# A change to a kernel

A Trainium2 kernel in Tile. Each change is traced through the code before it is run; then its result is given, and at the end why.

## The inputs

From the reference program:

~~~python
D_MODEL = 1024
BATCH = 1
SEQ = 256
DEPTH = 1
CHUNK = 64
EPS = 1e-6
GLA_HEADS = 4
GLA_DK = 128
GLA_DV = 128
GLA_LOWRANK = 16
GLA_TAU = 16.0
GLA_QK = GLA_HEADS * GLA_DK
GLA_V = GLA_HEADS * GLA_DV
SGU_GROUPS = 4
SGU_GROUP_DIM = 128
SGU_BLOCK = 128
SGU_W = SGU_GROUPS * SGU_GROUP_DIM
PEER_HEADS = 8
PEER_DKEY = 256
PEER_NKEYS = 128
PEER_TOPK = 16
PEER_EXPERTS = PEER_NKEYS * PEER_NKEYS
PEER_TOKEN_BLOCK = 128
IN_COLS = (GLA_QK, GLA_QK, GLA_V, GLA_V, GLA_LOWRANK, SGU_W, SGU_W, D_MODEL, D_MODEL)
IN_WIDTH = sum(IN_COLS)
GRID_W = 64
CTX_LEN = 256
RET_HEADS = 4
RET_DK = 256
RET_DV = 512
RET_CHUNK = 128
FOURIER_GROUPS = 4
FOURIER_DG = 256
D_FF = 2816
ROPE_BASE = 10000.0
N_MOD = 9
RET_QK = RET_HEADS * RET_DK
RET_V = RET_HEADS * RET_DV
FOURIER_W = FOURIER_GROUPS * FOURIER_DG
IN_COLS_2 = 2 * RET_QK + 2 * RET_V + FOURIER_W + 2 * D_MODEL
_drawn_inputs = setup_inputs
def setup_inputs(seed=0):
    out = dict(first_inputs(seed))
    for name, value in second_inputs(seed + 1).items():
        if name != "x":
            out[name + "_2"] = value
    return out
def setup_inputs(seed=0):
    import zlib
    import numpy as np
    out = dict(_drawn_inputs(seed))
    spreads = {}
    factors = {'gla_norm_g': 3.865,
     'sgu_ln_g': 6.014,
     'sgu_ln_b': 6.093,
     'sgu_b': 3.85,
     'final_g': 2.771,
     'c_ctx_2': 3.789,
     'b_ada_2': 3.154,
     'norm_ffn1_2': 8.0,
     'norm_mix_2': 8.0,
     'ret_gn_w_2': 25.823,
     'norm_ffn2_2': 31.095,
     'norm_final_2': 8.103}
    for name, (base, spread) in spreads.items():
        noise = np.random.default_rng([zlib.crc32(name.encode()), seed]).standard_normal(out[name].shape)
        drawn = base * np.exp(spread * noise) if base else spread * noise
        out[name] = __import__('jax').numpy.asarray(drawn.astype(out[name].dtype))
    for name, factor in factors.items():
        out[name] = (out[name] * factor).astype(out[name].dtype)
    return out
~~~

## The kernel

This version passes the check below. Parts that the changes do not touch are left out, as marked.

~~~python
from contextlib import ExitStack
import numpy as np
import concourse.bacc as _bacc
import concourse.bass as bass
import concourse.tile as _tile
from concourse import mybir
from concourse._compat import with_exitstack
from concourse.bass_utils import run_bass_kernel_spmd as _run
F32 = mybir.dt.float32
F32R = mybir.dt.float32r
F16 = mybir.dt.float16
U16 = mybir.dt.uint16
# ... lines 13 to 16 left out
P = 128
T = 256
D = 1024
KD = D // P
EPS = 1e-6
NEG = -3.0e38
NFF = 22
GSCALE = 16384.0
RAW = 3
# ... lines 26 to 32 stand in the diff
VOFF = {}
_o = 0
for _n, _w in VEC:
    VOFF[_n] = _o
    _o += _w
NVEC = _o
ROW = [("sgu_ln_g", 512), ("sgu_ln_b", 512), ("sgu_b", 512), ("decay", 8)]
class Emit:
    def __init__(self, nc, raw, split, ahead_raw, ahead_split):
# ... lines 42 to 44 left out
        self.late, self.soon = [], []
    def later(self, fn, n=0):
        self.late.append([n, fn])
    def late_now(self, fn):
        fn()
    def now(self):
        fs, self.soon = self.soon, []
# ... lines 52 to 58 left out
    def flush(self):
# ... lines 60 to 63 left out
    def run(self, items, begin=None):
        nc = self.nc
        units = [a for it in items if it[0] == "w" for a in (it[1] if isinstance(it[1], list) else [it[1]])]
        rows = [it[1] for it in items if it[0] == "r"]
        raws, splits, rowt = {}, {}, {}
        nd = ns = up = nr = ur = 0
        def fetch():
# ... lines 71 to 79 left out
            while ns < len(units) and ns < min(up + self.ahead_split, nd):
                r = raws.pop(ns)
# ... lines 82 to 89 left out
        for kind, ap, fn in items:
# ... lines 91 to 93 left out
            elif kind == "r":
                fn(rowt.pop(ur))
                ur += 1
            elif isinstance(ap, list):
                fn([splits.pop(up + n) for n in range(len(ap))])
# ... lines 99 to 102 left out
            else:
                fn(*splits.pop(up))
# ... lines 105 to 119 left out
def merge(main, fill, first=0, every=1.0):
    out, k, acc = [], 0, 0.0
    n = 0
    for it in main:
        out.append(it)
        if it[0] == "e":
            continue
        n += 1
        if n <= first:
            continue
        acc += every
        while acc >= 1.0 and k < len(fill):
            out.append(fill[k])
# ... lines 133 to 135 left out
def over(a, at, last, b):
    at = {n: list(x) for n, x in at.items()}
    total, done = sum(c for c, _ in b), 0.0
    for c, x in b:
        done += c
        at.setdefault(min(last, int(last * done / total)), []).extend(x)
    out = []
    for i, it in enumerate(a):
        out += at.pop(i, []) + [it]
    assert not at, at.keys()
    return out
def spread(a, b):
    out, j = [], 0
    for i, it in enumerate(a):
# ... lines 150 to 153 left out
        out.append(it)
    return out
@with_exitstack
def body(ctx, tc, I, out):
    nc = tc.nc
    act, dve, pe, pool = nc.scalar, nc.vector, nc.tensor, nc.gpsimd
    const = ctx.enter_context(tc.tile_pool(name="const", bufs=1))
    rawp = ctx.enter_context(tc.tile_pool(name="rawp", bufs=RAW))
    splp = ctx.enter_context(tc.tile_pool(name="splp", bufs=3))
    npool = ctx.enter_context(tc.tile_pool(name="npool", bufs=1))
    psA = ctx.enter_context(tc.tile_pool(name="psA", bufs=4, space=PSUM))
    psB = ctx.enter_context(tc.tile_pool(name="psB", bufs=4, space=PSUM))
    ctx.enter_context(tc.manual_schedule())
    em = Emit(nc, rawp, splp, RAW, 3)
# ... lines 168 to 177 left out
        act.activation(out=dummy, in_=one, func=func)
    vec = const.tile([P, NVEC], F32, name="vec")
    modx = const.tile([P, 72], F32, name="modx")
    modc = const.tile([P, 40], F32, name="modc")
    def V(name):
        w = dict(VEC)[name]
        return vec[:, VOFF[name]:VOFF[name] + w]
    Sx = ExitStack()
# ... lines 186 to 192 stand in the diff
        pe.matmul(o, whi, xlo, start=False, stop=False)
        pe.matmul(o, wlo, xhi, start=False, stop=stop)
    NSCR = {"pa": 6, "pb": 3, "pd": 4}
    def scr(wk, shape=(P, 512)):
        return wk.tile(list(shape), F32, name="scr", tag="scr", bufs=NSCR[wk.name])
    def ones_sum(qs, bank=bankB):
        ps = bank()
        for j, q in enumerate(qs):
# ... lines 201 to 206 left out
    def rstd_of(ps, n, width, wk):
        r = scr(wk)[:, :width]
        act.activation(out=r, in_=ps[:, :width], func=AF.Sqrt, bias=eps[:, 0:1], scale=1.0 / n)
        r2 = scr(wk)[:, :width]
        dve.reciprocal(out=r2, in_=r)
        return r2
    def parts(x, gain, y, wk, ready=None, pairs=range(4)):
        qs = []
        def his(*ps):
            for p in ps or pairs:
                for d in (2 * p + 1, 2 * p):
                    if ready is not None:
                        ready(d)
                    act.activation(out=y[0][:, d, 0:T], in_=x[:, d, :], func=AF.Identity, scale=gain[:, d:d + 1])
# ... lines 221 to 225 left out
        def squares():
            for p in pairs:
                qs.append(scr(wk))
                act.activation(out=qs[-1], in_=x[:, 2 * p:2 * p + 2, :].rearrange("p a t -> p (a t)"), func=AF.Square)
        return his, lows, squares, qs
    def parts_of(x, gain, y, wk, ready, then=None):
        his, lows, squares, qs = parts(x, gain, y, wk, ready)
# ... lines 233 to 248 left out
    def late_norm(x, r, gain, n, of, when, shift=None, lag=1):
        def f(d):
            hi, lo = n()
            t = of(d)
# ... lines 253 to 266 left out
    def shift_parts(c0, y):
        sh = modx[:, c0:c0 + 8].unsqueeze(2).to_broadcast([P, KD, 2])
        act.copy(y[0][:, :, T:T + 2], sh)
        dve.tensor_tensor(out=y[1][:, :, T:T + 2], in0=sh, in1=y[0][:, :, T:T + 2], op=ALU.subtract)
    def root(ps, scale=1.0 / D, bias=None):
        r = npool.tile([P, T], F32, name="rr", tag="rr", bufs=1)
        act.activation(out=r, in_=ps[:, :T], func=AF.Sqrt, bias=(eps if bias is None else bias)[:, 0:1], scale=scale)
# ... lines 274 to 287 left out
        lo = pl.tile([P, KD, full], F32R, name=tag + "lo", tag=tag + "lo")
# ... lines 289 to 294 left out
    def split_half(src, hi, lo):
        act.activation(out=hi, in_=src, func=AF.Copy, scale=0.5)
        dve.scalar_tensor_tensor(out=lo, in0=src, scalar=0.5, in1=hi, op0=ALU.mult, op1=ALU.subtract)
    def chunks(o, hi, lo, x, width, order=range(KD)):
# ... lines 299 to 302 left out
    def fm(ap, x, evac, bank=bankB):
        def fn(hi, lo):
            ps = bank()
            chunks(ps[:, :T], hi, lo, x(), T)
            em.later(lambda: evac(ps))
        return ("w", ap, fn)
    def tm(aps, xs, evac, bank):
        box = {}
        items = []
        for u in range(4):
            def fn(hi, lo, u=u):
                if u == 0:
                    box["ps"] = [[bank() for _ in range(2)] for _ in xs]
                for kk in range(2):
                    k = 2 * u + kk
                    sl = slice(kk * 512, kk * 512 + 512)
                    for i, x in enumerate(xs):
                        xh, xl = x()
                        for t in range(2):
                            ts = slice(t * P, t * P + P)
                            o = box["ps"][i][t]
                            pe.matmul(o, xh[:, k, ts], hi[:, sl], start=k == 0, stop=False)
                            pe.matmul(o, xh[:, k, ts], lo[:, sl], start=False, stop=False)
                            pe.matmul(o, xl[:, k, ts], hi[:, sl], start=False, stop=k == KD - 1)
                if u == 3:
                    for i in range(len(xs)):
                        for t in range(2):
                            em.later(lambda i=i, t=t: evac(i, t, box["ps"][i][t]))
            items.append(("w", aps[u], fn))
        return items
    class Acc:
        def __init__(self, bank=bankA):
            self.b, self.bank = None, bank
        def step(self, hi, lo, xh, xl, first, last):
            if first:
                self.b = [self.bank() for _ in range(4)]
            for d in range(KD):
                sl = slice(d * P, d * P + P)
                o = self.b[d // 2][:, (d % 2) * T:(d % 2) * T + T]
                mm3(o, hi[:, sl], lo[:, sl], xh, xl, first and d % 2 == 0, last and d % 2 == 1)
# ... lines 343 to 355 left out
    def ffn(w13, w2, y, nx, wk, done, rest, early, ctx=None, mc=None):
        acc = Acc()
        hold = {}
        items = []
        def gate_c(j):
            ps = hold.pop(("c", j))
# ... lines 362 to 365 left out
        def gate(j):
            pa_, pb_ = hold.pop(("ps", j, 0)), hold.pop(("ps", j, 1))
            both = ctx is not None and j >= early
            if j < early:
# ... lines 370 to 398 left out
        def bank(j, half):
            if ctx is None:
                return bankA() if j == 2 else bankB()
            return bankA() if j == half == 1 else bankB()
        def up0(sp):
            if ctx is not None:
                c = hold["c", 0] = bankB()
                for n, (hi, lo) in enumerate(sp):
# ... lines 407 to 412 left out
        def up(j, half):
            def fn(hi, lo):
                ps = hold["ps", j, half] = bank(j, half)
                if j >= early:
                    w = T if ctx is None else 2 * T
                    chunks(ps[:, :w], hi, lo, nx(), w)
                else:
                    if ctx is not None:
                        if half == 1:
                            hold["c", j] = bankA()
                        chunks(hold["c", j][:, half * T:half * T + T], hi, lo, ctx(), T)
                    chunks(ps[:, :T + 2], hi, lo, y(), T + 2)
                if half == 0:
                    if j < early and ctx is not None:
# ... lines 427 to 429 left out
        def down(j):
            def fn(hi, lo):
                mh, ml = hold.pop(("m", j))
                acc.step(hi, lo, mh, ml, j == 0, j == NFF - 1)
                f = hold.pop(("low", j + 2), None)
                if f is not None and ctx is None and j + 2 == NFF - 1:
                    em.soon.append(f)
                elif f is not None:
# ... lines 438 to 445 left out
        for j in range(1, NFF):
            items.append(("w", w13[NFF + j], up(j, 1)))
            items.append(("w", w13[j], up(j, 0)))
            if ctx is not None and j > 1:
                items.append(("w", w2[j - 2], down(j - 2)))
            elif 2 < j < NFF - 1:
                for n in (0, 1) if j == 3 else (j - 2,):
                    items.append(("w", w2[n], down(n)))
        for n in range(NFF - 2 if ctx is not None else NFF - 3, NFF):
            items.append(("w", w2[n], down(n)))
# ... lines 456 to 459 left out
    pa = A.enter_context(tc.tile_pool(name="pa", bufs=1))
    hst = A.enter_context(tc.tile_pool(name="hst0", bufs=1))
    x0 = hst.tile([P, KD, T], F32, name="x0")
    nc.sync.dma_start(out=x0[:, 0:4, :], in_=I["x"][:, 0:4, :])
    act.dma_start(out=vec, in_=I["vec"])
# ... lines 465 to 470 left out
    def load_cs(queue, *ns):
        for n in ns or range(2):
            queue.dma_start(out=K["cs"][n], in_=I["cc"][n].partition_broadcast(P))
    def silu_cs():
# ... lines 475 to 480 left out
    iota = state.tile([P, P, 4], F16, name="iota")
    pool.iota(iota, pattern=[[1, P], [0, 4]], base=0, channel_multiplier=0, allow_small_or_imprecise_dtypes=True)
# ... lines 483 to 486 left out
    starts = state.tile([P, 16], F16, name="starts")
    dve.memset(starts[:, 0:1], 0.0)
    pool.iota(starts[:, 1:4], pattern=[[8, 3]], base=16, channel_multiplier=0, allow_small_or_imprecise_dtypes=True)
    pool.iota(starts[:, 4:8], pattern=[[4, 4]], base=40, channel_multiplier=0, allow_small_or_imprecise_dtypes=True)
    pool.iota(starts[:, 8:16], pattern=[[1, 8]], base=56, channel_multiplier=0, allow_small_or_imprecise_dtypes=True)
# ... lines 492 to 502 left out
    pool.dma_start(out=wgu, in_=I["wgu"])
# ... lines 504 to 506 left out
    def load_rest():
        for nm in rows:
            nc.sync.dma_start(out=rows[nm], in_=I[nm].partition_broadcast(P))
        nc.sync.dma_start(out=wsT, in_=I["wsT"])
        for n in range(2):
            nc.sync.dma_start(out=kT[n], in_=I[("k1", "k2")[n]])
    n1 = npair(npool, "n")
    def begin(fetch):
        his, lows, squares, S["q"] = parts(x0, V("norm1_g"), Y1(), pa)
        em.ahead_raw, em.ahead_split = 1, 0
        fetch()
        nc.sync.dma_start(out=x0[:, 4:8, :], in_=I["x"][:, 4:8, :])
        em.ahead_raw = RAW
# ... lines 520 to 525 left out
        em.ahead_split = 3
        em.later(lambda: (squares(), qsum(S["q"])))
        em.later(norm1, 2)
    def norm1():
        S["r"] = root(ones_sum(S["q"][:1], bankA))
        dve.reciprocal(out=S["r"], in_=S["r"])
        late_norm(x0, S["r"], V("norm1_g"), lambda: n1, lambda d: scr(pa)[:, :T], [0, 0, 1, 1, 2, 2, 3, 3])
# ... lines 533 to 535 left out
    pool.dma_start(out=dr, in_=I["decay"].partition_broadcast(P))
# ... lines 537 to 571 left out
    def ev_act(dst, func, scale=1.0):
        def f(j):
            def g(ps):
                act.activation(out=dst[:, j, :], in_=ps[:, :T], func=func, scale=scale)
# ... lines 576 to 581 left out
    def gla_z():
# ... lines 583 to 585 left out
        def exps():
            m, a = [], []
            for t in range(2):
                m.append(scr(pa))
                dve.tensor_scalar(out=m[t], in0=b[t], scalar1=0.0, scalar2=None, op0=ALU.min)
                a.append(scr(pa))
# ... lines 592 to 604 left out
    def gla_k(t):
        def f():
            ps = bankB()
            pe.matmul(ps, maskL, la[:, t, :], start=True, stop=True)
            def g():
                e = scr(pa)
# ... lines 611 to 615 left out
        ps = bankB()
# ... lines 617 to 640 left out
    def gla_o(p):
        def f():
# ... lines 643 to 649 left out
            sq = scr(pa)
# ... lines 651 to 656 left out
    def gla_n():
        ps = bankB()
# ... lines 659 to 662 left out
        def g():
            r = pa.tile([P, 8], F32, name="gr")
            act.activation(out=r, in_=ps[:, 0:8], func=AF.Sqrt, bias=eps[:, 0:1], scale=1.0 / 128)
            sgu_sd()
            table(AF.Gelu_apprx_tanh)
# ... lines 668 to 670 left out
    def gla_r(p):
        def f():
            dg = scr(pa, (P, 4, P))
# ... lines 674 to 676 left out
            def g():
                S["gb", p] = bankA()
                pe.matmul(S["gb", p], ones, dg.rearrange("p n t -> p (n t)"), start=True, stop=True)
            em.later(g, 1)
        return ("e", None, f)
    def gla_y(p):
        def f():
            o, r = S["go", p][0], S["gb", p]
# ... lines 685 to 705 left out
    def sgu_ln(t):
        def f():
            mv, sd = S["mv", t], S["sd", t]
            dve.reciprocal(out=sd[:, 1:2], in_=sd[:, 0:1])
            n = scr(pa)
            dve.scalar_tensor_tensor(out=mv[:, 1:2], in0=mv[:, 0:1], scalar=-1.0, in1=sd[:, 1:2],
                                     op0=ALU.mult, op1=ALU.mult)
            act.activation(out=n, in_=gsv[:, t, :], func=AF.Identity, scale=sd[:, 1:2], bias=mv[:, 1:2])
# ... lines 714 to 716 left out
    def sgu_mix(p):
        def f():
# ... lines 719 to 724 left out
            def h():
                m = scr(pa, (P, 2, 2, P))
                bs = rows["sgu_b"].rearrange("p (g i) -> p g i", g=4)[:, 2 * p:2 * p + 2, :]
                dve.tensor_tensor(out=m, in0=ps.rearrange("p (g b i) -> p g b i", g=2, b=2),
                                  in1=bs.unsqueeze(2).to_broadcast([P, 2, 2, P]), op=ALU.add)
# ... lines 730 to 734 left out
    def ev_gelu_tm(i, t, ps):
        act.activation(out=gsv[:, t, :], in_=ps, func=AF.Gelu_apprx_tanh)
    w1 = I["w1"]
    evsu = ev_act(gsu, AF.Gelu_apprx_tanh)
    evga, evgb = ev_act(sga, AF.Tanh, 0.5), ev_act(sgb, AF.Tanh, 0.5)
    def first_unit(hi, lo):
        ps, (yh, yl) = bankA(), Y1()
# ... lines 742 to 754 left out
    units += tm(w1[13:17], [X1], ev_gelu_tm, bankA) + [fm(w1[17 + j], X1, evsu(j)) for j in range(4)]
    units += [fm(w1[25 + j], X1, evga(j)) for j in range(8)] + [fm(w1[33 + j], X1, evgb(j)) for j in range(8)]
    mh = pa.tile([P, KD, T], F32R, name="mh")
    ml = pa.tile([P, KD, T], F32R, name="ml")
    def branch(u, y, is_b):
        def fn(hi, lo):
# ... lines 761 to 767 left out
            ps3 = ps.rearrange("p (a t) -> p a t", a=2)
            def g():
                if is_b:
                    dve.scalar_tensor_tensor(out=sgb[:, j2, :], in0=sgb[:, j2, :], scalar=1.0, in1=ps3,
                                             op0=ALU.add, op1=ALU.mult)
                else:
                    t = scr(pa, (P, 2, T))
                    dve.scalar_tensor_tensor(out=t, in0=sga[:, j2, :], scalar=1.0, in1=ps3,
# ... lines 776 to 780 left out
    wb = [("w", I["wb"][u], branch(u, yb, True)) for u in range(4)]
    units += wb + [("w", I["wa"][u], branch(u, ya, False)) for u in range(4)]
# ... lines 783 to 795 left out
    def norm2():
        S["r"] = root(ones_sum(S["q"][:1]))
        table(AF.Gelu_apprx_tanh)
        dve.reciprocal(out=S["r"], in_=S["r"])
        hT["n2"] = npair(npool, "n")
        late_norm(hres, S["r"], V("norm2_g"), X2, lambda d: hres[:, d, :], [0, 0, 0, 0, 0, 1, 1, 1])
    units += [("w", I["wo"][k], wout(k)) for k in range(KD)]
    E = lambda f: ("e", None, f)
    def first_rows():
        em.rows(lambda n: pa.tile([P, 1024], F32, name="row", tag="row", bufs=2), 2, len(ADA_A))
    at = {3: [E(lambda: load_cs(act, 0))], 5: [E(lambda: load_cs(act, 1))], 7: [E(load_rest)], 9: [E(silu_cs)],
          10: [E(gla_z)], 12: [E(first_rows)], 15: [gla_k(1), gla_k(0)], 18: [E(gla_dec)],
          20: [E(mask_w), gla_kv(0)], 21: [gla_kv(1)], 22: [gla_kv(2)], 23: [gla_kv(3)],
          26: [E(sgu_st), gla_o(0), gla_o(1)], 29: [E(gla_n)], 30: [sgu_ln(0)], 31: [sgu_ln(1)], 33: [gla_r(0)],
          34: [sgu_mix(0), sgu_mix(1)], 37: [gla_r(1)], 39: [gla_y(0)], 42: [gla_y(1)]}
    def ada(j):
        def fn(raw):
            def dot(dst, w):
                dve.tensor_tensor_reduce(out=K["junk"] if w else raw, in0=raw, in1=K["cs"][w], scale=1.0,
# ... lines 815 to 821 left out
        return ("r", I["ada"][j], fn)
    adas = [ada(j) for j in range(72)]
    items = []
    for n, u in enumerate(units):
        items += at.get(n, []) + [u]
        if n in ADA_A:
            items.append(adas[ADA_A.index(n)])
    B = {}
    Bx = ExitStack()
    Gx = ExitStack()
    i1T = state.tile([P, T], F16, name="i1T")
    i2T = state.tile([P, T], F16, name="i2T")
    ghT = state.tile([P, T], F16, name="ghT")
    glT = state.tile([P, T], F16, name="glT")
    def X2():
# ... lines 837 to 846 stand in the diff
                B["v", s_, t] = pb.tile([P, 8, 16], F32, name=f"v{s_}{t}")
                B["i", s_, t] = pb.tile([P, 8, 16], U16, name=f"i{s_}{t}")
        for t in range(2):
            B["vals", t] = pb.tile([P, 8, 16], F32, name=f"vals{t}")
            B["ci", t] = pb.tile([P, 8, 16], U16, name=f"ci{t}")
    def ctx_norm(name, c0, x, qs, n):
        st = {}
        def a():
# ... lines 855 to 858 left out
            for j, q in enumerate(st["q"]):
# ... lines 860 to 873 left out
    def score(j):
        def f():
            q = B.pop(("qc", j))
# ... lines 877 to 882 left out
            em.soon.append(g)
# ... lines 884 to 901 left out
    def cand(t):
        def f():
            c = B["p"].tile([P, 8, 64], F32, name="cand", tag="cand", bufs=1)
            for a0, na, nb, c0 in SEG:
                dve.tensor_tensor(
                    out=c[:, :, c0:c0 + na * nb].rearrange("p h (a b) -> p h a b", a=na),
                    in0=B["v", 0, t][:, :, a0:a0 + na].unsqueeze(3).to_broadcast([P, 8, na, nb]),
                    in1=B["v", 1, t][:, :, 0:nb].unsqueeze(2).to_broadcast([P, 8, na, nb]), op=ALU.add)
# ... lines 910 to 915 left out
    def pick(t, s_):
        def a():
            pb = B["p"]
            ci = B["ci", t].rearrange("p h k -> p (h k)")
            pos = pb.tile([P, P], F16, name="ppos", tag="ppos", bufs=1)
            key = pb.tile([P, 8, 16], F16, name="pkey", tag="pkey", bufs=1)
            dve.tensor_copy(key, B["i", s_, t])
            if s_ == 0:
                dve.tensor_copy(pos, ci)
                st = pb.tile([P, 8, 16], F16, name="pstep", tag="pstep", bufs=1)
# ... lines 926 to 928 left out
            else:
                u = [pb.tile([P, P], U16, name=f"pu{n}", tag=f"pu{n}", bufs=1) for n in range(2)]
# ... lines 931 to 938 left out
        def b():
            pos, key = B["eq"]
            eq = B["p"].tile([P, P, 16], F16, name="peq", tag="peq", bufs=1)
            dve.tensor_tensor(out=eq, in0=pos.unsqueeze(2).to_broadcast([P, P, 16]),
                              in1=(starts if s_ == 0 else iota[:, 0:16, 0]).unsqueeze(1).to_broadcast([P, P, 16]),
                              op=ALU.is_ge if s_ == 0 else ALU.is_equal)
            B["eq"] = (eq, key)
        def c():
            eq, key = B["eq"]
            eq4 = eq.rearrange("p (h k) a -> p h k a", h=8)
            dve.tensor_tensor(out=eq4, in0=eq4, in1=key.unsqueeze(2).to_broadcast([P, 8, 16, 16]), op=ALU.mult)
# ... lines 950 to 954 left out
    def gates(t):
        def a():
            pb = B["p"]
            v = B["vals", t]
            B["ge"] = pb.tile([P, 4, P], F32, name="ge", tag="cand", bufs=1)
            e = B["ge"][:, 0, :].rearrange("p (h k) -> p h k", h=8)
            dve.tensor_tensor(out=e, in0=v, in1=v[:, :, 0:1].to_broadcast([P, 8, 16]), op=ALU.subtract)
            act.activation(out=e, in_=e, func=AF.Exp)
            B["e"] = e
        def b():
            pb, e = B["p"], B["e"]
            sm = pb.tile([P, 8], F32, name="gs", tag="gs", bufs=1)
            dve.tensor_reduce(out=sm, in_=e, axis=AX.X, op=ALU.add)
            rc = pb.tile([P, 8], F32, name="gr", tag="gr", bufs=1)
            dve.reciprocal(out=rc, in_=sm)
            dve.tensor_scalar(out=rc, in0=rc, scalar1=GSCALE, scalar2=None, op0=ALU.mult)
            dve.tensor_tensor(out=e, in0=e, in1=rc.unsqueeze(2).to_broadcast([P, 8, 16]), op=ALU.mult)
            e2 = e.rearrange("p h k -> p (h k)")
            h16 = pb.tile([P, P], F16, name="gh16", tag="gh16", bufs=1)
# ... lines 974 to 979 left out
        def c():
            h32, l32 = B["hl"]
            ps = bankB()
            for n, src in enumerate((B["x", 0, t], B["x", 1, t], h32, l32)):
                pe.matmul(ps[:, n * P:n * P + P], src, ident, start=True, stop=True)
            def g():
                for n, dst in enumerate((i1T, i2T, ghT, glT)):
                    dve.tensor_copy(dst[:, t * P:t * P + P], ps[:, n * P:n * P + P])
# ... lines 988 to 1039 stand in the diff
            B["q4"] = B["p"].tile([P, 4, T], F32, name="q4", tag="peq", bufs=1)
        for n in ns:
            q = B["q4"][:, 2 * n:2 * n + 2, :] if n < 2 else scr(B["p"], (P, 2, T))
            dve.tensor_tensor(out=q, in0=S["qb"][n].rearrange("p (a t) -> p a t", a=2),
                              in1=S["r"].unsqueeze(1).to_broadcast([P, 2, T]), op=ALU.mult)
            for a, j in enumerate(QB[n]):
                B["qc", j] = q[:, a, :]
    QB = [(0, 2), (1, 3), (4, 5), (6, 7), (8, 9)]
    S["qb"] = []
    def q_bank(n):
        if n == len(S["qb"]):
            S["qb"].append(bankA() if n < 4 else bankB())
        return S["qb"][n]
    def first_units(sp):
        ps = [q_bank(n) for n in range(2)]
        mm3s([p[:, :T] for p in ps], sp, *Y1(), T)
        em.later(norm2, 1)
    def early_q(j):
        n, a = [(n, js.index(j)) for n, js in enumerate(QB) if j in js][0]
# ... lines 1059 to 1065 stand in the diff
        n = min(j - 1, sc + (3 if j > NQ else 0))
        items += [score(i) for i in range(sc, n)]
        sc = n
        if j > NQ and j % 2 == 0:
            items.append(topk(0, (j - NQ) // 2 - 1))
        items.append(fm(I["wq"][j], X2, ev_qc(j)))
    assert sc == 14, sc
    tk = [(2.1, [topk(0, 2)]), (2.1, [topk(0, 3)]), (2.1, [topk(0, 4)]), (2.1, [topk(0, 5)]), (2.1, [topk(0, 6)]), (6.0, []), (2.1, [topk(0, 7)])]
    for t in range(2):
        tk += [(2.1, [topk(t, hh)]) for hh in range(8 if t else 0)]
# ... lines 1076 to 1105 stand in the diff
        K["junk"] = flat(part(24, 4))
    def load_ctx(n):
        pool.dma_start(out=part(40 + 4 * n, 4), in_=I["ctx"][:, 4 * n:4 * n + 4, :])
    def load_rows():
        em.rows(lambda n: flat(part(28 + 4 * (n % 3), 4)), 2, ADA_C)
    accp = Acc()
    def ready(b, a):
        ah, al = apair()
# ... lines 1114 to 1136 stand in the diff
    E_ = {}
    Ex = ExitStack()
    def open_pd():
        Gx.close()
        Sx.close()
        pd = Ex.enter_context(tc.tile_pool(name="pd", bufs=1))
        E_["p"] = pd
        E_["x"] = pd.tile([P, KD, T], F32, name="x")
        h1 = pd.tile([P, KD, T], F32, name="h1")
# ... lines 1146 to 1152 left out
        dve.tensor_copy(E_["w"], w.unsqueeze(2).to_broadcast([P, KD, P]))
# ... lines 1154 to 1167 left out
    def rest_c():
        pd, x, h1, qs, fg = E_["p"], E_["x"], E_["h1"], E_["q"], V("final_g")
        ps = bankA()
# ... lines 1171 to 1178 left out
        em.later(silu_cs, 2)
        def add(a, b):
            dve.tensor_tensor(out=qs[a], in0=qs[a], in1=qs[b], op=ALU.add)
        def sum_x():
            s1 = ones_sum(qs[:1])
            E_["r1"] = scr(pd)[:, :T]
            act.activation(out=E_["r1"], in_=s1[:, :T], func=AF.Sqrt, bias=eps[:, 0:1], scale=1.0 / D)
            table(AF.Silu)
        def x_c(d):
            dve.scalar_tensor_tensor(out=x[:, d, :], in0=h1[:, d, :], scalar=fg[:, d:d + 1], in1=E_["r1"],
                                     op0=ALU.mult, op1=ALU.mult)
            if d < KD - 1:
                return
        steps = [lambda: add(0, 1), lambda: add(2, 3), lambda: add(0, 2), sum_x,
                 lambda: dve.reciprocal(out=E_["r1"], in_=E_["r1"])] + [lambda d=d: x_c(d) for d in range(KD)]
        for n, f in enumerate(steps):
            em.later(f, 2 * n + 8)
# ... lines 1196 to 1215 stand in the diff
                                  lambda: [flat(part(48 + 2 * j, 2)) for j in range(4)], lambda: B["n"])
    def nc_pair():
        B["n"] = npair(npool, "n")
    second = [ev(b) for b in range(64, P - 2)]
    n = len(ADA_A)
# ... lines 1221 to 1227 stand in the diff
            items += steps.pop(0)
    assert not steps
    items += [("e", None, em.flush), ("e", None, open_pd), ev(P - 2), ev(P - 1)]
    def gain_of(pl, name, c0):
        g = pl.tile([P, KD], F32, name="gain", tag="gain", bufs=3)
        dve.scalar_tensor_tensor(out=g, in0=modx[:, c0:c0 + 8], scalar=1.0, in1=V(name), op0=ALU.add, op1=ALU.mult)
        return g
    def half_gate(c0, factor):
# ... lines 1236 to 1244 left out
    def x_prep(name, c0, g0, factor, y):
        E_["hg"] = half_gate(g0, factor)
# ... lines 1247 to 1266 left out
    def open_d():
        M["p"] = Mx.enter_context(tc.tile_pool(name="pm", bufs=1))
        M["ctx"] = M["p"].tile([P, KD, T], F32, name="ctx", tag="cx", bufs=1)
        pool.dma_start(out=M["ctx"], in_=I["ctx"])
        E_["fx"] = ExitStack()
        fp = E_["fp"] = E_["fx"].enter_context(tc.tile_pool(name="pf", bufs=1))
# ... lines 1273 to 1279 left out
        load_cs(pool)
# ... lines 1281 to 1294 left out
    def f1_done(acc):
# ... lines 1296 to 1299 left out
        def squares():
            table(AF.Sqrt)
            E_["q"] = [scr(E_["p"]) for _ in range(4)]
            for j, q in enumerate(E_["q"]):
                act.activation(out=q, in_=flat(x[:, 2 * j:2 * j + 2, :]), func=AF.Square)
            x_sums(AF.Exp)
        def norm():
            E_["n"] = npair(npool, "n")
            late_norm(x, E_["r"], E_["g"], XN, lambda d: scr(E_["p"])[:, :T], range(KD), modx[:, 24:32])
# ... lines 1309 to 1312 left out
    def down_c(j):
# ... lines 1314 to 1317 left out
        return ("w", I["f2a"][j], fn)
    def XC():
        return M["nc"]
    def ctx_done():
# ... lines 1322 to 1327 left out
        a, q, b, c = ctx_norm("norm_mix_2", 24, lambda: M["ctx"], lambda: [scr(E_["p"]) for _ in range(4)], XC)
# ... lines 1329 to 1331 left out
    def open_k():
        E_["fx"].close()
        ps = Mx.enter_context(tc.tile_pool(name="psg", bufs=1))
# ... lines 1335 to 1337 left out
        pk = M["k"] = Kx.enter_context(tc.tile_pool(name="pk", bufs=1))
# ... lines 1339 to 1346 left out
        pool.dma_start(out=M["rope"], in_=I["tab"][:, 0:2 * T].rearrange("p (a t) -> p a t", a=2))
        E_["fx"] = ExitStack()
        E_["fp"] = E_["fx"].enter_context(tc.tile_pool(name="pe", bufs=1))
# ... lines 1350 to 1361 left out
    def open_r():
        E_["fx"].close()
        M["r"] = Ax.enter_context(tc.tile_pool(name="pr", bufs=1))
    def ev_gate(name, j):
        def f(ps):
            act.activation(out=M[name][:, j, :], in_=ps[:, :T], func=AF.Tanh, scale=0.5)
        return f
    def dist_x():
# ... lines 1370 to 1373 left out
        pool.iota(d, pattern=[[1, 384]], base=-128, channel_multiplier=-1, allow_small_or_imprecise_dtypes=True)
# ... lines 1375 to 1378 left out
    def dist_c():
        w = E_["fp"].tile([P, 2, 384], F32, name="dw", tag="dw", bufs=1)
        M["dw"] = w
        pool.iota(w[:, 0, :], pattern=[[1, 384]], base=128, channel_multiplier=-1,
                  allow_small_or_imprecise_dtypes=True)
        pool.iota(w[:, 1, :], pattern=[[-1, 384]], base=384, channel_multiplier=1,
                  allow_small_or_imprecise_dtypes=True)
    def powers(e, h):
        for n in range(2):
            act.activation(out=e[n], in_=M["dw"][:, n, :], func=AF.Exp, scale=lg[:, n * 4 + h:n * 4 + h + 1])
# ... lines 1389 to 1400 left out
    def qk(h, which):
        def rot(ps):
            M["ps"] = ps
        def rot2(ps1):
# ... lines 1405 to 1407 left out
            t = [scr(pd, (P, 2, T)) for _ in range(2)]
            for i in range(2):
                dve.tensor_tensor(out=t[i], in0=ps[i][:, :T].unsqueeze(1).to_broadcast([P, 2, T]), in1=rope,
                                  op=ALU.mult)
            u = scr(pd, (P, 2, T))
# ... lines 1413 to 1415 left out
        def both(n, f):
# ... lines 1417 to 1421 left out
            return ("w", I["wqk"][8 + 2 * h + n], fn)
        if which:
            return [both(0, rot), both(1, rot2)]
        return [fm(I["wqk"][2 * h], XN, rot), fm(I["wqk"][2 * h + 1], XN, rot2)]
    def ev_v(i, t, ps):
        hi, lo = M["vc" if i else "vx"]
        v = scr(E_["p"])
        sm = E_["p"].tile([P, 2], F32, name="vsum", tag="vsum", bufs=4)
        act.activation(out=v, in_=ps, func=AF.Copy, accum_out=sm[:, 0:1])
# ... lines 1431 to 1434 left out
    def gunit(h, j):
        def ev(ps):
            act.activation(out=E_["h1"][:, 4 * (h % 2) + j, :], in_=ps[:, :T], func=AF.Silu)
            if j == 3:
                table(AF.Sqrt)
        return fm(I["wg"][4 * h + j], XN, ev)
    def att_s(h):
        def f():
            sc = [M["r"].tile([P, 4, T], F32R, name=n, tag=n, bufs=1) for n in ("sch", "scl")]
            qh, ql = M["qx"]
            def weigh(p, ps):
                s = scr(E_["p"], (P, 2, T))
# ... lines 1447 to 1451 left out
            for p in range(2):
                ps = bankB()
                kh, kl = M["kc" if p else "kx"]
                for t in range(2):
                    ts = slice(t * P, t * P + P)
                    for n in range(2):
                        mm3(ps[:, t * T:t * T + T], kh[:, n, ts], kl[:, n, ts], qh[:, n, :], ql[:, n, :], n == 0, n == 1)
                em.soon.append(lambda p=p, ps=ps: weigh(p, ps))
            M["sc", h] = sc
        return ("e", None, f)
    def att_o(h):
        def f():
            sc = M.pop(("sc", h))
# ... lines 1465 to 1467 left out
            for p in range(2):
# ... lines 1469 to 1476 left out
                q = scr(pd)
# ... lines 1478 to 1484 left out
                ns.append(n)
# ... lines 1486 to 1492 left out
    def att_n(h):
        def f():
            ns, s = M.pop(("o", h))
            pd = E_["p"]
            p2 = bankB()
            pe.matmul(p2[:, :T], ones, s[:, :T], start=True, stop=False)
            pe.matmul(p2[:, :T], ones, s[:, T:], start=False, stop=True)
            def g():
                r = rstd_of(p2, 512, T, pd)
                for n in ns:
                    dve.tensor_tensor(out=n, in0=n, in1=r.unsqueeze(1).to_broadcast([P, 2, T]), op=ALU.mult)
# ... lines 1504 to 1506 left out
    def att_y(h):
        def f():
            yh, yl = M["y"][h]
            for p, n in enumerate(M.pop(("n", h))):
# ... lines 1511 to 1529 left out
    def open_four():
        Ax.close()
        Kx.close()
        po = Kx.enter_context(tc.tile_pool(name="po", bufs=1))
# ... lines 1534 to 1537 left out
        pool.dma_start(out=csl, in_=I["tab"][:, 512:1028].rearrange("p (a t) -> p a t", a=2))
        pool.dma_start(out=M["cd"], in_=I["tab"][:, 1028:1796].rearrange("p (s a t) -> p s a t", s=3, a=2))
# ... lines 1540 to 1542 left out
    def four1(g, a):
        def f():
# ... lines 1545 to 1552 left out
            em.soon.append(lambda: act.copy(q, ps[:, 0:258]))
        return ("e", None, f)
    def four2(g):
        def f():
# ... lines 1557 to 1563 left out
            o = scr(E_["p"], (P, 2, T))
# ... lines 1565 to 1729 left out
~~~

## The check

Each version is built for the chip and then run in the instruction-level simulator with its race detector on. The run must end, and the outputs must be finite and agree with the reference within bounds. A version can fail by a data race, a semaphore race, a deadlock, NaN or inf, wrong values, a read of memory that it has not written, or a refusal by the build. The simulator fills memory that was never written with NaN and refuses most reads of bytes that still belong to an earlier tile. Tile gives a tile its slot at its first write; tiles of one tag take their slots in the order in which the code first writes them, while other ready work may be reordered; a deadlock over slots is found when the kernel is built.

## Change 1, to the kernel above

~~~diff
--- before.py
+++ after.py
@@ -26,7 +26,8 @@
 WARM = 18
 ADA_A = (18, 20, 22, 24, 49)
 ADA_C = 16
-TKE, GB0, GB1 = 64, 66, 59
+TKE, GB0, GB1 = 63, 64, 58
+NE = 7
 VEC = [("norm1_g", 8), ("gla_norm_g", 4), ("norm2_g", 8), ("final_g", 8), ("b_ada_2", 72),
        ("norm_ffn1_2", 8), ("norm_mix_2", 8), ("ret_gn_w_2", 16), ("norm_ffn2_2", 8),
        ("norm_final_2", 8)]
@@ -186,7 +187,7 @@
     state = Sx.enter_context(tc.tile_pool(name="state", bufs=1))
     dram = ctx.enter_context(tc.tile_pool(name="dram", bufs=1, space=bass.MemoryType.DRAM))
     hD = dram.tile([P, KD, T], F32, name="hD")
-    uD = dram.tile([P, 64, T], F32, name="uD")
+    uD = dram.tile([P, P, T], F32, name="uD")
     ORDER = [1, 0, 3, 2, 5, 4, 7, 6]
     def mm3(o, whi, wlo, xhi, xlo, start, stop):
         pe.matmul(o, whi, xhi, start=start, stop=False)
@@ -837,10 +838,8 @@
         return hT["n2"]
     def open_b():
         A.close()
-        g0 = Gx.enter_context(tc.tile_pool(name="g0", bufs=1))
-        B["G", 0] = g0.tile([P, 64, T], F32, name="G0")
         pb = Bx.enter_context(tc.tile_pool(name="pb", bufs=1))
-        B["p"] = pb
+        B["p"] = B["pu"] = pb
         for s_ in range(2):
             for t in range(2):
                 B["s", s_, t] = pb.tile([P, 8, P], F32, name=f"s{s_}{t}", tag=f"s{s_}{t}", bufs=1)
@@ -988,52 +987,39 @@
             em.later(g)
         return [(0.5, [("e", None, a)]), (1.5, [("e", None, b)]), (2.0, []), (1.5, [("e", None, c)])]
     NG = 8
-    def gbuild(half, g):
+    def gbuild(g):
         ts = slice(g * NG, g * NG + NG)
         box = {}
         def one_hot():
-            pb = B["pg"]
-            def of(t, n):
-                return t[:, ts].rearrange("p (g t) -> p g t", g=2).unsqueeze(2).to_broadcast([P, 2, n, 4])
-            def keys(lo, n):
-                return iota[:, lo:lo + n, :].unsqueeze(1).to_broadcast([P, 2, n, 4])
-            p1 = pb.tile([P, 2, 64, 4], F16, name="p1", tag="p1", bufs=2)
-            dve.tensor_tensor(out=p1, in0=keys(half * 64, 64), in1=of(i1T, 64), op=ALU.is_equal)
+            pb = B["p"]
+            def of(t):
+                return t[:, ts].rearrange("p (g t) -> p g t", g=2).unsqueeze(2).to_broadcast([P, 2, P, 4])
+            keys = iota.unsqueeze(1).to_broadcast([P, 2, P, 4])
+            p1 = pb.tile([P, 2, P, 4], F16, name="p1", tag="p1", bufs=2)
+            dve.tensor_tensor(out=p1, in0=keys, in1=of(i1T), op=ALU.is_equal)
             p2 = pb.tile([P, 2, P, 4], F16, name="p2", tag="p2", bufs=2)
-            dve.tensor_tensor(out=p2, in0=keys(0, P), in1=of(i2T, P), op=ALU.is_equal)
-            ph = pb.tile([P, 2, 64, 4], F16, name="ph", tag="ph", bufs=2)
-            dve.tensor_tensor(out=ph, in0=p1, in1=of(ghT, 64), op=ALU.mult)
-            dve.tensor_tensor(out=p1, in0=p1, in1=of(glT, 64), op=ALU.mult)
+            dve.tensor_tensor(out=p2, in0=keys, in1=of(i2T), op=ALU.is_equal)
+            ph = pb.tile([P, 2, P, 4], F16, name="ph", tag="ph", bufs=2)
+            dve.tensor_tensor(out=ph, in0=p1, in1=of(ghT), op=ALU.mult)
+            dve.tensor_tensor(out=p1, in0=p1, in1=of(glT), op=ALU.mult)
             box["t"] = (p2, p1, ph)
-        def place():
-            p2, p1, ph = box.pop("t")
+        def place(g4):
+            p2, p1, ph = box["t"]
             ps = bankB()
-            for i in range(NG):
-                o = ps[:, i * 64:i * 64 + 64]
-                g4, t4 = i // 4, i % 4
+            for t4 in range(4):
+                o = ps[:, t4 * P:t4 * P + P]
                 pe.matmul(o, p2[:, g4, :, t4], ph[:, g4, :, t4], start=True, stop=False)
                 pe.matmul(o, p2[:, g4, :, t4], p1[:, g4, :, t4], start=False, stop=True)
-            ps3 = ps.rearrange("p (t i) -> p t i", t=NG)
-            o3 = B["G", half][:, :, ts].rearrange("p i t -> p t i")
-            if half == 0:
-                em.later(lambda: dve.scalar_tensor_tensor(out=o3, in0=ps3, scalar=1.0 / GSCALE, in1=o3,
-                                                          op0=ALU.mult, op1=ALU.mult))
-            else:
-                em.later(lambda: act.activation(out=o3, in_=ps3, func=AF.Copy, scale=1.0 / GSCALE))
-        return ("e", None, one_hot), ("e", None, place)
-    def open_pg():
-        B["pg"] = B["p"]
-    def expert_u0(b):
+            ps3 = ps.rearrange("p (t i) -> p t i", t=4)
+            t0 = g * NG + 4 * g4
+            o3 = B["G"][:, :, t0:t0 + 4].rearrange("p i t -> p t i")
+            em.later(lambda: act.activation(out=o3, in_=ps3, func=AF.Copy, scale=1.0 / GSCALE))
+        return ("e", None, one_hot), ("e", None, lambda: place(0)), ("e", None, lambda: place(1))
+    def expert_u(b):
         def ev(ps):
-            act.activation(out=B["G", 0][:, b, :], in_=ps[:, :T], func=AF.Gelu_apprx_tanh)
-        return fm(I["pu"][b], X2, ev)
-    def expert_e(b):
-        def ev(ps):
-            if b % 2 == 0:
-                B["early"] = scr(B["p"], (P, 2, T))
-            act.activation(out=B["early"][:, b % 2, :], in_=ps[:, :T], func=AF.Gelu_apprx_tanh)
-            if b % 2 == 1:
-                pool.dma_start(out=uD[:, b - 65:b - 63, :], in_=B["early"])
+            u = B["pu"].tile([P, T], F32, name="act", tag="act", bufs=2)
+            act.activation(out=u, in_=ps[:, :T], func=AF.Gelu_apprx_tanh)
+            pool.dma_start(out=uD[:, b, :], in_=u)
         return fm(I["pu"][b], X2, ev)
     def first_q(ns):
         if 0 in ns:
@@ -1059,7 +1045,7 @@
         return unit_y(I["wq"][j], Y1, lambda ps: None, lambda: q_bank(n)[:, a * T:a * T + T], T)
     NQ = 2 * len(QB)
     items += [("w", list(I["wq"][0:2]), first_units)] + [early_q(j) for j in range(2, NQ - 1)]
-    items += [("e", None, em.flush), ("e", None, open_b), ("e", None, open_pg), ("e", None, lambda: first_q(range(4)))]
+    items += [("e", None, em.flush), ("e", None, open_b), ("e", None, lambda: first_q(range(4)))]
     items += [early_q(NQ - 1), ("e", None, lambda: first_q([4]))]
     sc = 0
     for j in range(NQ, 16):
@@ -1076,30 +1062,40 @@
         tk += [(2.0, [cand(t)])] + [(1.7, [topc(t, hh)]) for hh in range(0, 8, 2)]
         ga_ = gates(t)
         tk += pick(t, 0) + ga_[:1] + pick(t, 1) + ga_[1:]
-    ub = [expert_u0(b) for b in range(64)]
+    ub = [expert_u(b) for b in range(P)]
     ub[1:1] = [score(15)]
     ub[0:0] = [score(14)]
-    ub += [expert_e(b) for b in range(64, P)]
     gb = {}
     for g in range(T // NG):
-        for n, it in enumerate(gbuild(0, g)):
-            gb.setdefault(GB0 + g * GB1 // 31 + 2 * n, []).append(it)
-    for b in range(2):
-        gb[GB0 + GB1 + 3 + b] = [E(lambda b=b: ready(b, B["G", 0][:, b, :]))]
+        for n, it in enumerate(gbuild(g)):
+            gb.setdefault(GB0 + g * GB1 // 31 + 1 + n, []).append(it)
+    gb[GB0] = [E(em.flush), E(lambda: open_g())]
+    gb.setdefault(GB0 + GB1 - 4, []).append(E(lambda: load_early(0)))
+    gb[GB0 + GB1 + 3] = [E(em.flush), E(lambda: open_e()), E(lambda: gated(0))]
+    gb[GB0 + GB1 + 4] = [E(lambda: ready1(0)), E(em.flush)]
+    gb[GB0 + GB1 + 5] = [E(lambda: ready1(1))]
     items += over(ub, gb, TKE, tk)
     C = {}
     Cgx = ExitStack()
-    def open_c():
+    def open_g():
         Bx.close()
-        g1 = Gx.enter_context(tc.tile_pool(name="g1", bufs=1))
-        B["G", 1] = g1.tile([P, 64, T], F32, name="G1")
-        B["pg"] = Cgx.enter_context(tc.tile_pool(name="pg", bufs=1))
+        g = Gx.enter_context(tc.tile_pool(name="g", bufs=1))
+        B["G"] = g.tile([P, P, T], F32, name="G")
+        B["pu"] = Gx.enter_context(tc.tile_pool(name="pu", bufs=1))
+        C["e", 0] = B["pu"].tile([P, 2, T], F32, name="early0")
+        B["p"] = Cgx.enter_context(tc.tile_pool(name="pg", bufs=1))
+    def open_e():
+        Cgx.close()
+        B["pe"] = Gx.enter_context(tc.tile_pool(name="pear", bufs=NE - 1))
+        for n in range(1, NE):
+            load_early(n)
     def part(a, n):
-        return B["G", 0][:, a:a + n, :]
+        return B["G"][:, a:a + n, :]
     def flat(t):
         return t.rearrange("p a t -> p (a t)")
     def load_early(n):
-        C["e", n] = part(2 * (n % 8), 2)
+        if n > 0:
+            C["e", n] = B["pe"].tile([P, 2, T], F32, name="early", tag="early")
         pool.dma_start(out=C["e", n], in_=uD[:, 2 * n:2 * n + 2, :])
     def open_rows():
         K["cs"] = [flat(part(16 + 4 * n, 4)) for n in range(2)]
@@ -1114,23 +1110,21 @@
         split(a, ah, al)
         C["a", b] = (ah, al)
     def ready1(b):
-        n = b // 2 - 32
+        n = b // 2
         ready(b, C["e", n][:, b % 2, :])
         if b % 2 == 0:
             em.later(lambda: gated(n + 1))
-        elif n + 8 < 32:
-            load_early(n + 8)
+        elif 0 < n and n + NE - 1 < 64:
+            load_early(n + NE - 1)
     def gated(n):
-        if n < 32:
-            dve.tensor_tensor(out=C["e", n], in0=C["e", n], in1=B["G", 1][:, 2 * n:2 * n + 2, :], op=ALU.mult)
+        if n < 64:
+            dve.tensor_tensor(out=C["e", n], in0=C["e", n], in1=part(2 * n, 2), op=ALU.mult)
     def expert_v(b):
         def fn(hi, lo):
             ah, al = C.pop(("a", b))
             accp.step(hi, lo, ah, al, b == 0, b == P - 1)
             if b == P - 1:
                 done_c()
-            elif b < 62:
-                em.soon.append(lambda: ready(b + 2, B["G", 0][:, b + 2, :]))
             elif b < P - 2:
                 em.soon.append(lambda: ready1(b + 2))
         return fn
@@ -1196,20 +1190,12 @@
     def ev(b):
         return ("w", I["pv"][b], expert_v(b))
     first = []
-    places = {}
-    for g in range(T // NG):
-        for n, it in enumerate(gbuild(1, g)):
-            places.setdefault((58 * g + 30) // 31 + 2 * n, []).append(it)
-    places[60].append(E(lambda: em.later(lambda: gated(0))))
-    loads = {36: lambda: load_early(0), 38: lambda: load_early(1), 40: lambda: load_early(2),
-             42: lambda: load_early(3), 44: lambda: load_cs(pool, 0), 46: lambda: load_cs(pool, 1), 48: lambda: load_early(4),
-             50: lambda: load_early(5), 52: lambda: load_ctx(0), 54: lambda: load_ctx(1), 55: silu_cs,
-             56: lambda: load_early(6), 58: lambda: load_early(7), 60: load_rows}
+    loads = {44: lambda: load_cs(pool, 0), 46: lambda: load_cs(pool, 1), 52: lambda: load_ctx(0),
+             54: lambda: load_ctx(1), 55: silu_cs, 60: load_rows}
     for b in range(64):
         if b == 44:
             first.append(E(open_rows))
         first += [ev(b)]
-        first += places.get(b, [])
         if b in loads:
             first.append(E(loads[b]))
     nca, ncq, ncb, ncc = ctx_norm("norm_ffn1_2", 0, lambda: part(40, 8),
@@ -1221,7 +1207,7 @@
     steps = [[a] for a in adas[n:ADA_C]] + [[("e", None, f)] for f in (
         lambda: (nc_pair(), table(AF.Sqrt), nca()), ncq, lambda: em.later(lambda: ncb(AF.Silu)),
         lambda: em.later(lambda: ncc([0, 1, 2, 3, 4, 5, 6, 7])))]
-    items += [("e", None, open_c)] + first + [("e", None, Cgx.close)]
+    items += first
     for i, u in enumerate(second):
         items.append(u)
         if i > 1 and i % 3 == 0 and steps:
~~~

### Trace

1. The diff in order.
- Constants: TKE, GB0, GB1 become 63, 64, 58; NE = 7 is new.
- `uD` grows from 64 to 128 blocks in DRAM.
- `open_b` drops `g0` and `B["G", 0]`; `B["pu"]` is an alias of pool pb.
- `gbuild(g)` loses its half: `p1` and `ph` become [P,2,P,4] F16, and the return is one_hot, place(0), place(1), where each place takes one PSUM bank and an ACT copy into `B["G"]`.
- `expert_u` replaces `expert_u0` and `expert_e`; tag "act", bufs 2, and a DMA to `uD[:, b, :]`.
- `open_pg` leaves the item list.
- `ub` holds 128 expert_u; the dict `gb` is rebuilt with entries for open_g, load_early(0), open_e, gated(0), ready1(0) and ready1(1).
- `open_g` and `open_e` replace `open_c`: tile G of [P,128,T], pools pu, pg, pear.
- `load_early`, `ready1`, `gated` and `expert_v` use n = b // 2 over 64 pairs.
- The interleaved `gbuild(1, g)` items and the old early loads go, and so does the `Cgx.close` item.

2. Is `ub` long enough for the keys? After the two insertions it reads score14, u0, score15, u1, and so on: 130 items, with u_b at index b + 2 for b ≥ 1. The highest key is 64 + 58 + 5 = 127, so `assert not at` holds.

3. Do the top-k items finish before pool pb closes? `over` puts them at `min(last, int(last * done / total))`, at most 63. `open_g` sits at key 64 after an `em.flush`, so the queued evacuations of `gates` into `i1T`, `i2T`, `ghT`, `glT` are emitted first, and those four tiles are in `state`, not pb. This closes.

4. uD: who writes each block before it is read? `expert_u(b)` writes `uD[:, b, :]` in its evacuation. `load_early(0)` at index 118 reads blocks 0 and 1, written long before. `open_e` at index 125 loads n = 1 to 6, blocks 2 to 13. `ready1` loads n + 6 from n = 1 on, up to 63. Blocks 126 and 127 come at indices 128 and 129, ahead of any load of n = 63. A DMA that reads what an earlier DMA wrote must wait on the first one's completion semaphore (the Trainium skill's DMA page); Tile places such waits from the accesses it tracks, and `uD` is a pool tile.

5. The pear slots: bufs = NE - 1 = 6 and six loads at `open_e`. `load_early(n + 6)` is traced in `ready1` for odd b = 2n + 1, after `ready` of both blocks of n, so the slot's last reader comes earlier in the code. At n = 1 it loads 7, at n = 57 it loads 63, and n = 58 gives 64, which the condition stops. `gated(n + 1)` finds `C["e", n + 1]` loaded; `gated(64)` does nothing. No cycle.

6. PSUM in `place`: four outputs of 128 fp32 fill 512 columns, exactly one bank. Each output runs start=True and then start=False before the next start=True. The Trainium skill's PSUM page says a `first_mm` matmul clears the bits of the whole bank and not its data; each pair is already complete when the next start clears bits, so the sums stand. The ACT read of fp32 PSUM into SBUF is legal, and the one-hot inputs are SBUF F16 on VectorE.

7. Are all 256 token columns of G written? `place(g4)` writes `B["G"][:, :, t0:t0 + 4]` with t0 = 8g + 4·g4. The schedule key is `GB0 + g * GB1 // 31 + 1 + n`.
- First trip, g = 0: keys 65, 66, 67, so columns 0 to 3 and 4 to 7.
- Middle, g = 16: 16·58 // 31 = 29, so keys 94, 95, 96 and columns 128 to 135.
- Last, g = 31: 31·58 // 31 = 58, so keys 123, 124, 125. place(0), columns 248 to 251, is at 124; place(1), columns 252 to 255, is at 125.

8. Does any later line touch key 125? The load of early 0 uses `gb.setdefault(GB0 + GB1 - 4, []).append`, key 118, and keeps what is there. The next line is `gb[GB0 + GB1 + 3] = [E(em.flush), E(lambda: open_e()), E(lambda: gated(0))]`, a plain assignment to 64 + 58 + 3 = 125. That is the key that holds place(1) of g = 31, so the list is replaced and the item is never emitted. g = 30 has 30·58 // 31 = 56, keys 121 to 123, which are untouched. `gb[GB0]` is 64, below the first key, so it replaces nothing; keys 126 and 127 hold nothing from the loop. The removed code had its last place at 66 + 59 + 2 = 127 and its assignments at 128 and 129, so they did not meet.

9. Is G[:, :, 252:256] written some other way? The printed writers of `B["G"]` are only the activation in `place` and, much later, `part(...)` reuse for cs, ctx and rows. No memset of G is printed. `gated(0)`, in that same replacing list, reads `part(2 * n, 2)`, that is G[:, 0:2, 0:256], including columns 252 to 255. Those bytes lie where pools closed before `open_g` were, or in memory that nothing has written. Either way the first `tensor_tensor` of `gated(0)` reads bytes that G never received.

10. Space after `open_g`: G takes 131072 bytes, early0 and two act slots 4096, and p1, p2, ph with two slots each 12288. Pool pg was 8192 before beside two 64 KiB tiles, so growth of this phase is 8 KiB. Pear's 6 × 2048 = 12288 takes the place of pg. Visible `rawp`, `splp`, `npool` and `state` add roughly 57 KiB, but `apair` and parts of const and state are left out, so the total cannot be formed; a refusal remains possible and is not shown.

11. Weighing: the pool moves, DRAM order, pear slots and PSUM groups close. The replaced entry at key 125 is certain on every schedule: four token columns of G are unwritten when `gated(0)` reads them. The forecast is a refused read of unwritten or foreign bytes, with an SBUF refusal by the build as the lesser chance.

Verdict before the run: it reads memory that it has not written, or goes out of bounds (chance of passing: 3 in 100).

### Result

The version read memory that it had not written, or went out of bounds.

~~~text
RuntimeError: Attempt to read data for sbuf tensor G_5359 (id: 694) accessed memory that's potentially conflicting with
  - s00_2514 (line 845, id: 319)
~~~

## Trying a fix

Step 8 found it: key 125 loses place(1) of g = 31. G_5359 is the tile read, at columns 252 to 255; s00_2514, line 845, is the pb tile whose bytes lie under G's first blocks. The repair must keep that item ahead of the flush; no other assignment meets a filled key.

~~~diff
--- before.py
+++ after.py
@@ -1072,5 +1072,5 @@
     gb[GB0] = [E(em.flush), E(lambda: open_g())]
     gb.setdefault(GB0 + GB1 - 4, []).append(E(lambda: load_early(0)))
-    gb[GB0 + GB1 + 3] = [E(em.flush), E(lambda: open_e()), E(lambda: gated(0))]
+    gb.setdefault(GB0 + GB1 + 3, []).extend([E(em.flush), E(lambda: open_e()), E(lambda: gated(0))])
     gb[GB0 + GB1 + 4] = [E(lambda: ready1(0)), E(em.flush)]
     gb[GB0 + GB1 + 5] = [E(lambda: ready1(1))]
~~~

Key 125 now runs place(1) of g = 31, then the flush that emits its ACT copy, then `open_e` and `gated(0)`. All 256 columns of G are written before the first read, and pg closes after its last matmul. The build already accepted the space, and the patch adds no pool and no SBUF tile. What remains is a later fault hidden by the first, in the early loads or in the reuse of G's blocks; none is visible. Chance of passing: 85 in 100.

The patched version passed the check.

The run confirms that keeping `place(1)` of g = 31 ends the refused read, and that no later read, race or slot fault shows; nothing was run on a chip. The patch cures the fault and gives up nothing of the change. That `s00` lies under G's first blocks rests on left-out allocations: it is likely, and the cure does not depend on it. No other printed place needs the mend.

## Why change 1 failed

An assignment to a dict key replaces the list that the key held, and only an emitted item writes its part of a tile; here the read of the rest is refused because its bytes still belong to an earlier tile, by the rule that the check states. Before the change the last `place` key and the keys assigned after the loop did not meet, so plain assignment was harmless. On a chip (not run) the last four tokens would be gated with leftover bytes, hence wrong results.

The trace in hindsight. Step 8 decided it, and step 9 followed it to the read in `gated(0)`; that this is the read reported is likely, as the message names no instruction. The numbers of steps 2, 7 and 8 hold when recounted. Step 10 rested on left-out allocations and gave no total; the run that reached the simulator shows that the build did not refuse the kernel for space. Step 9 left open whether the bytes were foreign or never written; the message names `s00`, a tile of the closed pool pb. Its list of printed uses of G is not complete: `K["junk"]` in `part(24, 4)` and the tiles of `part(48 + 2 * j, 2)` given to `ctx_norm` are missing, but they come later and do not change the forecast. The patched version has the same pools, pear slots and DRAM order, and the item it restores has PSUM groups of the same form, so the closings of steps 3 to 6 stand in the simulator.

To carry over. When a schedule is a dict of lists filled by a loop and then given extra entries, compute the keys already filled and compare them with every plain assignment that follows, since a changed spacing or item count can make one overwrite a work item.
